# A change to a kernel

A Trainium2 kernel in raw Bass. Each change is traced through the code before it is run; then its result is given, and at the end why.

## The inputs

From the reference program:

~~~python
D_MODEL = 2048
BATCH = 1
SEQ = 256
DEPTH = 2
CHUNK = 64
N_A = DEPTH // 2
N_B = DEPTH - N_A
CONV_WIDTH = 31
SB_HEADS = 16
SB_HEAD_DIM = D_MODEL // SB_HEADS
Q_BLOCK = 128
PEER_HEADS = 8
N_KEYS = 128
N_EXPERTS = N_KEYS * N_KEYS
PEER_TOPK = 16
D_QUERY = 256
D_QHALF = D_QUERY // 2
TOKEN_BLOCK = 128
ALPHA = (2.0 * DEPTH) ** 0.25
DEEPNORM_BETA = (8.0 * DEPTH) ** -0.25
LN_EPS = 1e-5
kernel_name = "yoco_conformer_stickbreaking_peer"
_drawn_inputs = setup_inputs
def setup_inputs(seed: int = 0) -> dict:
    key = jax.random.key(seed)
    ks = jax.random.split(key, 20)
    D = D_MODEL
    f32 = jnp.float32
    nrm = lambda k, shape, scale: jax.random.normal(k, shape, f32) * scale
    return {
        "x": jax.random.normal(ks[0], (BATCH, SEQ, D), f32),
        "conv_w_in": nrm(ks[1], (N_A, D, 2 * D), D ** -0.5),
        "conv_b_in": nrm(ks[2], (N_A, 2 * D), 0.02),
        "conv_w_dw": nrm(ks[3], (N_A, CONV_WIDTH, 1, D), CONV_WIDTH ** -0.5),
        "conv_b_dw": nrm(ks[4], (N_A, D), 0.02),
        "conv_ln_g": 1.0 + nrm(ks[5], (N_A, D), 0.02),
        "conv_ln_b": nrm(ks[6], (N_A, D), 0.02),
        "conv_w_out": nrm(ks[7], (N_A, D, D), D ** -0.5 * DEEPNORM_BETA),
        "conv_b_out": nrm(ks[8], (N_A, D), 0.02),
        "attn_w_kv": jnp.concatenate([
            nrm(ks[9], (D, D), D ** -0.5),
            nrm(ks[10], (D, D), D ** -0.5 * DEEPNORM_BETA)], axis=1),
        "attn_w_q": nrm(ks[11], (N_B, D, D), D ** -0.5),
        "attn_w_o": nrm(ks[12], (N_B, D, D), D ** -0.5 * DEEPNORM_BETA),
        "peer_w_q": nrm(ks[13], (DEPTH, D, PEER_HEADS * D_QUERY), D ** -0.5),
        "peer_sub_keys": nrm(ks[14], (DEPTH, PEER_HEADS, 2, N_KEYS, D_QHALF), D_QHALF ** -0.5),
        "peer_u": nrm(ks[15], (DEPTH, N_EXPERTS, D), D ** -0.5),
        "peer_v": nrm(ks[16], (DEPTH, N_EXPERTS, D), DEEPNORM_BETA),
        "ln_g": 1.0 + nrm(ks[17], (DEPTH, 2, D), 0.02),
        "ln_b": nrm(ks[18], (DEPTH, 2, D), 0.02),
    }
def setup_inputs(seed=0):
    import zlib
    import numpy as np
    out = dict(_drawn_inputs(seed))
    spreads = {}
    factors = {}
    for name, (base, spread) in spreads.items():
        noise = np.random.default_rng([zlib.crc32(name.encode()), seed]).standard_normal(out[name].shape)
        drawn = base * np.exp(spread * noise) if base else spread * noise
        out[name] = __import__('jax').numpy.asarray(drawn.astype(out[name].dtype))
    for name, factor in factors.items():
        out[name] = (out[name] * factor).astype(out[name].dtype)
    return out
~~~

## The kernel

This version passes the check below. Parts that the changes do not touch are left out, as marked.

~~~python
from contextlib import ExitStack
import concourse.bass as bass
from concourse import mybir
F32 = mybir.dt.float32
F32R = mybir.dt.float32r
U32 = mybir.dt.uint32
ALU = mybir.AluOpType
ACT = mybir.ActivationFunctionType
AX_X = mybir.AxisListType.X
P = 128
LN_EPS = 1e-5
TOPK = 16
RING = 4
# ... lines 14 to 34 left out
EARLY_HEADS = 4
def build(nc, x, conv_w_in, conv_b_in, conv_w_dw, conv_b_dw, conv_ln_g, conv_ln_b, conv_w_out, conv_b_out,
          attn_w_kv, attn_w_q, attn_w_o, peer_w_q, peer_sub_keys, peer_u, peer_v, ln_g, ln_b, out):
    _, S, D = x.shape
    KC = D // P
    TB = S // P
# ... lines 41 to 43 left out
    LAYERS, PH, _, NKEY, DQ = peer_sub_keys.shape
    HC = PH * 2
    NEXP = peer_u.shape[1]
    SLOTS = PH * TOPK
# ... lines 48 to 59 left out
    def head_at(h):
        return HEAD_STEPS * h + (PART_STEPS if h >= EARLY_HEADS else 0)
    def part_at(tb, half):
        n = 2 * tb + half
        return HEAD_STEPS * (PH if n else EARLY_HEADS) + PART_STEPS * n
    Q = D // 512
    PANELS = 8
    assert TB == 2 and KC == 16 and Q == 4 and NKEY == P and DQ == P and HC == KC
    P_OUT, P_WQ = 2 * PANELS, [3 * PANELS, 8 * PANELS]
    P_K, P_V, P_Q, P_O = 4 * PANELS, 5 * PANELS, 6 * PANELS, 7 * PANELS
    HALVES = 2 * PANELS
# ... lines 71 to 74 left out
    U_OUT, U_WQ = first_half(P_OUT), [first_half(n) for n in P_WQ]
    U_K, U_V, U_Q, U_O = first_half(P_K), first_half(P_V), first_half(P_Q), first_half(P_O)
    TOKEN_MAJOR = (range(U_OUT, U_OUT + HALVES), range(U_V, U_V + HALVES), range(U_O, U_O + HALVES))
    with ExitStack() as ctx:
        def sb(name, shape, dt=F32):
            return ctx.enter_context(nc.sbuf_tensor(name, shape, dt))
        def sem(name):
            return ctx.enter_context(nc.semaphore(name))
        ps = ctx.enter_context(nc.psum_tensor("ps", [P, 8, 512], F32))
# ... lines 84 to 89 left out
        ring = sb("ring", [P, RING, 2 * D])
        work_at = nc.sbuf_base
        work = sb("work", [P, 20480])
        ident = sb("ident", [P, P])
# ... lines 94 to 111 left out
        logits = sb("logits", [P, PH, TOPK])
        row_j = sb("row_j", [P, 2, SLOTS], U32)
        row_f = sb("row_f", [P, 2, SLOTS])
        gsum = sb("gsum", [P, 2, PH])
        by_slot = sb("by_slot", [P, TB, 3, P])
        row_e = nc.alloc_sbuf_tensor_at("row_e", [P, TB, 2, SLOTS], F32, offset=vec_at)
        x_hi = nc.alloc_sbuf_tensor_at("x_hi", [P, KC, S], F32R, offset=x_chan_at)
        x_lo = nc.alloc_sbuf_tensor_at("x_lo", [P, KC, S], F32R, offset=work_at + 4 * 12288)
# ... lines 120 to 122 left out
        w_hi = nc.alloc_sbuf_tensor_at("w_hi", [P, 2, D], F32R, offset=ring_at + 4 * 2 * 2 * D)
        w_lo = nc.alloc_sbuf_tensor_at("w_lo", [P, 2, D], F32R, offset=ring_at + 4 * 3 * 2 * D)
# ... lines 125 to 156 left out
        q_now = view(0, 8, S)
        key_s = view(2048, TB, HC, TOPK)
        key_i = view(2560, TB, HC, TOPK).bitcast(U32)
        key_f = view(3072, HC, TOPK)
        best_s = view(3328, TB, PH, TOPK)
        best_j = view(3584, TB, PH, TOPK).bitcast(U32)
        score = view(4096, TB, HC * NKEY)
# ... lines 164 to 169 left out
        sk_raw = view(16384, HC, P)
        sk_t = view(8704, HC, P)
# ... lines 172 to 174 left out
        AW = S + P
        att = view(16384, 5, AW)
        soft = view(16384 + 5 * AW, 3, AW)
        consts = sem("consts")
        x_loaded, vec_loaded, bias_loaded = sem("x_loaded"), sem("vec_loaded"), sem("bias_loaded")
        rows_loaded, sk_loaded, stored = sem("rows_loaded"), sem("sk_loaded"), sem("stored")
        panel = [sem(f"panel{i}") for i in range(RING)]
        u_row = [sem(f"u_row{i}") for i in range(U_RING)]
        open_row = [sem(f"open_row{i}") for i in range(OPEN_TILES)]
        g_row = [sem(f"g_row{i}") for i in range(G_RING)]
        v_all = [sem(f"v_all{i}") for i in range(D_RING)]
        v_last = [sem(f"v_last{i}") for i in range(2)]
        vec_t, vec_taken = sem("vec_t"), sem("vec_taken")
        xt_ready, xt_taken = sem("xt_ready"), sem("xt_taken")
        first_sum = sem("first_sum")
        bank_sum = sem("bank_sum")
# ... lines 191 to 196 stand in the diff
        bank_claimed = sem("bank_claimed")
        x_biased, res_placed = sem("x_biased"), sem("res_placed")
        glu_done = sem("glu_done")
        conv_steps = sem("conv_steps")
        ch_stat, ch_steps, ch_act = sem("ch_stat"), sem("ch_steps"), sem("ch_act")
        shifted, squared = sem("shifted"), sem("squared")
        ln_steps = [sem(f"ln_steps{i}") for i in range(4)]
        ln_act = [sem(f"ln_act{i}") for i in range(4)]
        sk_ready, sk_taken = sem("sk_ready"), sem("sk_taken")
        score_ready = sem("score_ready")
        score_taken = sem("score_taken")
        route = [sem(f"route{i}") for i in range(LAYERS)]
        route_exp = sem("route_exp")
        index_copied, pool_tick = sem("index_copied"), sem("pool_tick")
        u_used = sem("u_used")
        dot_x_turned, dot_x_taken = sem("dot_x_turned"), sem("dot_x_taken")
# ... lines 213 to 238 left out
        def landed(n):
            if n < P_OUT:
                return n // RING + 1
            return P_OUT // RING + (n - P_OUT) // 2 + 1
# ... lines 243 to 247 left out
        def half_as(buf, u):
            v = buf[:, u % 2, :]
            return v if any(u in r for r in TOKEN_MAJOR) else v.rearrange("p (c n) -> p c n", c=KC)
        def buffer_free(u):
            return max(IN_HALVES, IN_HALVES + u - 1)
# ... lines 253 to 293 left out
        def _(sp):
# ... lines 295 to 298 left out
            def load_chan(w, n, col):
                sp.dma_start(panel_chan(n % RING), by_columns(w)[:, :, col:col + 256]).then_inc(panel[n % RING], 16)
# ... lines 301 to 306 left out
            def load_keys(layer):
                sp.dma_start(sk_raw, peer_sub_keys[layer].rearrange("h c k d -> k (h c) d")).then_inc(sk_loaded, 16)
            w_in = conv_w_in[0]
            for n in range(RING // 2):
# ... lines 311 to 319 left out
            for n in range(RING // 2, RING):
                load_chan(w_in, n, (n % 2) * D + (n // 2) * 256)
            load_keys(0)
            with sp.Fori(1, 2 * PANELS // RING) as i:
                for s in range(RING):
                    sp.wait_ge(proj, 2 * RING * i + (2 * s - 2 * RING + (2 if s % 2 else 3)))
                    sp.dma_start(panel_chan(s), by_columns(w_in)[:, :, bass.ds(i * 512 + ((s % 2) * D + (s // 2) * 256), 256)]) \
                      .then_inc(panel[s], 16)
            def load_split(w, n, p, token_major=False, col=0):
                local = n - P_OUT
                if local < 2:
                    sp.wait_ge(proj, IN_HALVES - 5 + local)
                elif n >= P_K + 2 or n < P_K:
                    sp.wait_ge(w_split, 2 * (local - 1))
# ... lines 334 to 338 left out
            for p in range(PANELS):
# ... lines 340 to 342 left out
            for p in range(PANELS):
                load_split(peer_w_q[0], P_WQ[0] + p, p)
            def load_v(layer):
# ... lines 346 to 349 left out
                with sp.Fori(0, full) as i:
                    for k in range(D_RING):
                        sp.wait_ge(d_used, i * D_RING + (layer * NKEY + k + 1))
                        sp.dma_start(all_v[:, k, :], rows[bass.ds(i * (D_RING * P) + k * P, P), HALF:D]).then_inc(v_all[k], 16)
# ... lines 354 to 365 left out
            for p in range(PANELS):
                load_split(attn_w_kv, P_K + p, p)
            load_rows(2)
            for p in range(PANELS):
                load_split(attn_w_kv, P_V + p, p, True, D)
            for p in range(PANELS):
                load_split(attn_w_q[0], P_Q + p, p)
            for p in range(PANELS):
# ... lines 374 to 377 left out
            for p in range(PANELS):
                load_split(peer_w_q[1], P_WQ[1] + p, p)
# ... lines 380 to 387 left out
        def _(pool):
# ... lines 389 to 393 left out
            pool.affine_select(ident[:, :], ones[:, :], pattern=[[-1, P]], base=0, channel_multiplier=1,
# ... lines 395 to 401 left out
            pool.tensor_scalar(alpha_ident[:, :], ident[:, :], ALPHA, None, ALU.mult).then_inc(consts, 1)
            def split_half(u):
                pool.wait_ge(w_rounded, u + 1)
                pool.wait_ge(proj, buffer_free(u))
                whole = u in TOKEN_MAJOR[0]
                for q in range(Q):
                    part = slice(q * 512, (q + 1) * 512) if whole else (slice(None), slice(q * Q, (q + 1) * Q))
                    last = pool.tensor_tensor(out=half_as(w_lo, u)[:, part] if whole else half_as(w_lo, u)[:, part[1], :],
                                              in0=raw_half(u)[:, part] if whole else raw_half(u)[:, part[1], :],
                                              in1=(half_as(w_hi, u)[:, part] if whole else half_as(w_hi, u)[:, part[1], :]).bitcast(F32),
                                              op=ALU.subtract)
                last.then_inc(w_split, 1)
            for layer in range(LAYERS):
                pool.wait_ge(w_split, U_WQ[layer])
                def copy_numbers(half, tb, slots, copies):
                    pool.tensor_copy(index_now[:, half, :], index[:, tb, slots]).then_inc(index_copied, 1)
                    pool.wait_ge(index_copied, copies)
                    pool.sem_inc(pool_tick, 1)
                def issue(tile, half, s, landed_in):
                    pool.indirect_dma_start(
                        tile, None, u_tab, bass.IndirectOffsetOnAxis(ap=index_now[:, half, s:s + 1], axis=0)).then_inc(landed_in, 16)
                def gather_tile(half, s, turns, uses):
                    if s in TURNED:
                        pool.wait_ge(u_turned, turns + (2 * TURNED.index(s) + 2))
                    else:
                        pool.wait_ge(u_used, uses + (DOTTED.index(s) + 1))
                    pool.sem_inc(pool_tick, 1)
                    issue(u_tile(s), half, s, u_row[s])
                def gather_group(tb, group, half, i=None, first=0):
                    n = (layer * TB + tb) * GROUPS + group
                    copies = layer * (TB * GROUPS + V_COPIES) + tb * GROUPS + group + 1
                    slot = group * U_RING
                    if i is None:
                        copy_numbers(half, tb, slice(slot, slot + U_RING), copies)
                    else:
                        copy_numbers(half, tb, bass.ds(i * (2 * U_RING) + slot, U_RING), i * 2 + copies)
                    for s in range(first):
                        issue(u_tile(s), half, s, u_row[s])
                    for s in range(first, U_RING):
                        gather_tile(half, s, n * (2 * NT) if i is None else i * (4 * NT) + n * (2 * NT),
# ... lines 442 to 448 stand in the diff
                            issue(first_tile(s), 0, s, first_row(s))
                    if u == HALVES - 2:
                        pool.wait_ge(w_split, U_WQ[layer] + HALVES - 2)
                        for s in range(2, 4):
                            issue(first_tile(s), 0, s, first_row(s))
                pool.wait_ge(w_split, U_WQ[layer] + HALVES)
                for s in range(4, 6):
                    issue(first_tile(s), 0, s, first_row(s))
                pool.wait_ge(proj, 2 * (P_WQ[layer] + PANELS))
                for s in range(6, U_RING):
                    issue(first_tile(s), 0, s, first_row(s))
                gather_group(0, 1, 1, None, OPEN_TILES)
                with pool.Fori(0, GROUPS // 4 - 1) as i:
                    for half in range(2):
                        gather_group(0, 2 + half, half, i)
                for tb, part in ((0, 1), (1, 0), (1, 1)):
                    pool.wait_ge(route[layer], part_at(tb, part) + PART_INDEX)
                    with pool.Fori(0, GROUPS // 4) as i:
# ... lines 467 to 471 left out
                def gather_add(n):
                    pool.wait_ge(g_used, layer * ADDS + n + 1)
                    pool.indirect_dma_start(
                        add_tile(n % G_RING), None, v_tab,
                        bass.IndirectOffsetOnAxis(ap=index_v[:, n % TB, n // TB:n // TB + 1], axis=0)).then_inc(g_row[n % G_RING], 16)
                def gather_tail(j):
                    n = TILES - TAIL + j
                    pool.indirect_dma_start(
                        tail_tile(j), None, v_tab,
                        bass.IndirectOffsetOnAxis(ap=index_v[:, n % TB, n // TB:n // TB + 1], axis=0)).then_inc(tail_row[j], 16)
# ... lines 482 to 502 left out
                def gather_adds(half, first_slot, count, copies, n):
                    pool.tensor_copy(index_add[:, half, :, 0:count], index_v[:, :, first_slot]).then_inc(index_copied, 1)
                    pool.wait_ge(index_copied, copies)
                    pool.sem_inc(pool_tick, 1)
                    for k in range(TB * count):
                        pool.wait_ge(g_used, n + k)
                        pool.sem_inc(pool_tick, 1)
                        pool.indirect_dma_start(
                            add_tile(k), None, v_tab,
                            bass.IndirectOffsetOnAxis(ap=index_add[:, half, k % TB, k // TB:k // TB + 1], axis=0)).then_inc(g_row[k], 16)
                with pool.Fori(opened // 2, LOOP_ADDS // (2 * G_RING)) as i:
                    for half in range(2):
                        gather_adds(half, bass.ds(i * (2 * per) + half * per, per), per, i * 2 + (copied + half + 1),
# ... lines 516 to 522 left out
                if layer == 0:
                    pool.wait_ge(w_split, U_K)
# ... lines 525 to 527 left out
        def _(pe):
            pe.sem_inc(d_used, D_RING)
            pe.sem_inc(u_turned, 2 * NT)
            pe.sem_inc(h_steps, 2)
            pe.sem_inc(set_used, SETS)
            def turn_x(n):
                for tb in range(TB):
                    if n == 0 and tb == 0:
                        pe.wait_ge(x_loaded, 16 * TB)
                    for j in range(KC // 4):
                        if n:
                            pe.wait_ge(ln_steps[n - 1], row_done(n - 1, tb, j))
                        for c in range(4):
                            mm = pe.transpose(ps[:, Q * tb + j, c * P:(c + 1) * P],
                                              x_tok[:, tb, (4 * j + c) * P:(4 * j + c + 1) * P], ident[:, :])
                        mm.then_inc(xt_ready, 1)
            def passes(k, u, hi, lo, cols, x_cols):
                for w, xx in ((w_hi, hi), (w_hi, lo), (w_lo, hi)):
                    yield half_as(w, u)[:, k, cols] if cols is not None else half_as(w, u), xx[:, k, x_cols]
            def multiply_chan(u, j, split_from=None):
                for k in range(KC):
                    if split_from is not None and k % 4 == 0:
                        pe.wait_ge(x_split, split_from + k // 4 + 1)
                    for t, (w, xx) in enumerate(passes(k, u, x_hi, x_lo, slice(0, P), slice(0, S))):
                        mm = pe.matmul(ps[:, j, 0:S], w, xx, start=(k == 0 and t == 0), stop=(k == KC - 1 and t == 2))
                mm.then_inc(proj, 1)
            def split_chan(u0, taken0, split_from):
                with pe.Fori(0, HALVES // 8) as i:
                    for j in range(8):
                        pe.wait_ge(w_split, i * 8 + (u0 + j + 1))
                        pe.wait_ge(chunk_taken, i * 8 + (taken0 + j + 1))
                        multiply_chan(u0 + j, j, None if j else split_from)
            def split_tok(u0, hi, lo, ready, add, bank_free=None):
                def multiply(k, tb):
                    for q in range(Q):
# ... lines 563 to 566 left out
                        for t, (w, xx) in enumerate(passes(k, u0 + k, hi, lo, None, slice(tb * P, (tb + 1) * P))):
                            mm = pe.matmul(ps[:, Q * tb + q, :], xx, w[:, q * 512:(q + 1) * 512],
                                           start=(not add and k == 0 and t == 0), stop=(k == KC - 1 and t == 2),
                                           skip_group_check=True)
                    return mm
                for k in range(KC):
                    pe.wait_ge(w_split, u0 + k + 1)
                    ready(k)
                    mm = multiply(k, 0)
                    if k < KC - 2:
                        multiply(k, 1).then_inc(proj, 1)
                mm.then_inc(first_sum, 1)
                for k in range(KC - 2, KC):
                    multiply(k, 1).then_inc(proj, 1)
            def residual(tb, q):
                return pe.matmul(ps[:, Q * tb + q, :], alpha_ident[:, :], x_tok[:, tb, q * 512:(q + 1) * 512],
                                 start=True, stop=True, skip_group_check=True)
            pe.wait_ge(consts, 9)
            turn_x(0)
            def claim(tb, q):
                ident_16 = ident[:, :].bitcast(mybir.dt.bfloat16)
                pe.matmul(ps[:, Q * tb + q, :], ident_16[:, 0:P], ident_16.unsqueeze(1).to_broadcast([P, 2, 2 * P]),
                          start=True, stop=True, skip_group_check=True).then_inc(bank_claimed, 1)
            def biased(tb, q):
                pe.matmul(ps[:, Q * tb + q, :], ident[:, :], x_tok[:, tb, q * 512:(q + 1) * 512],
                          start=True, stop=True, skip_group_check=True)
            def hidden_bank(i, bank):
                pe.wait_ge(glu_done, i * 4 + (bank + 1))
                for kind in range(2):
# ... lines 596 to 602 left out
                    mm.then_inc(proj, 1)
            def hidden(first, last):
                with pe.Fori(first, last) as i:
                    for bank in range(4):
                        hidden_bank(i, bank)
            pe.wait_ge(xt_taken, KC // 4 * TB)
# ... lines 609 to 611 left out
            pe.wait_ge(xt_taken, KC // 4 * TB)
            pe.transpose(ps[:, 6, 0:nv], vec_raw[0:nv, :], ident[0:nv, 0:nv]).then_inc(vec_t, 1)
            RT = W * KC // 4
            for r in range(4):
                mm = pe.transpose(ps[:, 7, r * RT:(r + 1) * RT], taps_raw[0:RT, r, :], ident[0:RT, 0:RT])
# ... lines 617 to 632 left out
            for n in range(KC):
                if n == 4:
                    pe.wait_ge(glu_done, KC + 4)
                    claim(0, 3)
                pe.wait_ge(shifted, n + 1)
                mm = pe.matmul(ps[:, 7, 0:S], mean_ones, conv[:, n, :], start=(n == 0), stop=(n == KC - 1), skip_group_check=True)
                if n == KC - 1:
                    mm.then_inc(ch_stat, 1)
                pe.wait_ge(squared, n + 1)
                mm = pe.matmul(ps[:, 6, 0:S], mean_ones, squares[:, n, :], start=(n == 0), stop=(n == KC - 1), skip_group_check=True)
            mm.then_inc(ch_stat, 1)
            pe.wait_ge(ch_steps, 2)
            pe.wait_ge(x_biased, 2 * TB)
            biased(1, 3)
            pe.wait_ge(ch_steps, 4)
            biased(1, 2)
            pe.wait_ge(res_placed, 6)
# ... lines 650 to 677 stand in the diff
                    for tb in range(TB):
                        for c in range(2):
                            mm = pe.transpose(ps[:, tb, c * P:(c + 1) * P], row_e[:, tb, c, :], ident[:, :])
                        mm.then_inc(numbers_ready, 1)
                def turn_coef(tb):
                    pe.wait_ge(numbers_taken, (layer + 1) * TB)
                    pe.wait_ge(coef_done, layer * TB + tb + 1)
                    pe.transpose(ps[:, coef_bank(tb), 0:P], coef[:, tb, :], ident[:, :]).then_inc(slot_ready, 1)
                def mix_pair(i, step, off):
                    for b in range(2):
                        n = 2 * off + b + 1
                        pe.wait_ge(hot_ready, i * (2 * step) + (layer * BATCHES + n))
                        pe.wait_ge(mix_taken, i * (2 * step) + (layer * TB * BATCHES + n))
                        for k in range(BATCH):
                            mm = pe.matmul(ps[:, mix_bank(0, b), k * P:(k + 1) * P], hot_2[:, b, k, :], hot_1[:, b, k, :], start=True, stop=True)
                        mm.then_inc(mix_ready, 1)
                def mix_round(i):
# ... lines 695 to 703 left out
                def turn_dot_x(tb):
                    for h in range(2):
                        for c in range(KC // 2):
                            k = h * (KC // 2) + c
                            mm = pe.transpose(turned_banks(h)[:, c, :], x_tok[:, tb, k * P:(k + 1) * P], ident[:, :])
                        mm.then_inc(dot_x_turned, 1)
                    pe.wait_ge(dot_x_taken, 2 * (layer * TB + tb + 1))
                def turned_dots(tb, i, opening=False):
                    base = (layer * TB + tb) * GROUPS
                    for e, s in enumerate(TURNED):
# ... lines 714 to 718 left out
                        for h in range(2):
                            pe.wait_ge(u_taken, i * (2 * NT) + (2 * n + h + 1))
                            for c in range(KC // 2):
                                k = h * (KC // 2) + c
                                mm = pe.transpose(turned_banks(h)[:, c, :], (first_tile if opening else u_tile)(s)[:, k * P:(k + 1) * P], ident[:, :])
                            mm.then_inc(u_turned, 1)
                        pe.wait_ge(h_taken, i * NT + (n + 1))
                        for h in range(2):
                            pe.wait_ge(u_taken, i * (2 * NT) + (2 * n + h + 3))
                            for c in range(KC // 2):
                                mm = pe.matmul(ps[:, 2 + e, 0:P], u_chan[:, h, c, :], x_dot[:, h * (KC // 2) + c, :],
                                               start=(h == 0 and c == 0), stop=(h == 1 and c == KC // 2 - 1), skip_group_check=True)
# ... lines 731 to 733 left out
                with pe.Fori(1, GROUPS) as i:
# ... lines 735 to 740 left out
                with pe.Fori(0, DOUBLE) as i:
# ... lines 742 to 744 left out
                with pe.Fori(2 * DOUBLE, GROUPS) as i:
# ... lines 746 to 752 left out
                with pe.Fori(0, ROUNDS) as i:
# ... lines 754 to 758 left out
                def weigh(row, tile):
                    for tb in range(TB):
                        for q in range(Q // 2, Q):
                            mm = pe.matmul(ps[:, dense_bank(tb, q), :], mix[tb][:, row, :], tile[:, q * 512 - HALF:(q + 1) * 512 - HALF],
                                           start=False, stop=True, skip_group_check=True)
# ... lines 764 to 773 left out
                for m, j in enumerate(TAIL_ORDER[0]):
                    pe.wait_ge(tail_diag, layer * (TAIL // TB) + m + 1)
                    pe.wait_ge(tail_row[j], (layer + 1) * 16)
                    for q in range(Q // 2):
                        mm = pe.matmul(ps[:, q, :], tail_weight(j), tail_tile(j)[:, q * 512:(q + 1) * 512],
                                       start=False, stop=True, skip_group_check=True)
# ... lines 780 to 783 left out
            split_tok(U_V, x_hi, x_lo, lambda k: None, False, lambda b: pe.wait_ge(chunk_taken, 8 + 16 + 8 + b + 1))
            for t in range(-2, HEADS + 3):
                if t + 2 < HEADS:
                    h = t + 2
                    pe.wait_ge(v_taken, Q + h + 1 if h < 2 else 8)
                    pe.wait_ge(w_split, U_Q + h + 1)
                    if h >= 2:
                        pe.wait_ge(chunk_taken, 8 + 32 + h - 1)
                    multiply_chan(U_Q + h, 6 + h % 2)
                if t == HEADS - 1:
                    pe.wait_ge(chunk_taken, 8 + 48)
                    for b in (6, 7):
                        residual(b // Q, b % Q)
                if 0 <= t + 1 < HEADS:
                    h = t + 1
                    pe.wait_ge(chunk_taken, 8 + 32 + h + 1)
# ... lines 800 to 803 left out
                if 0 <= t - 3:
# ... lines 805 to 809 left out
                    pe.matmul(ps[:, b, 0:S], v_tok[:, 0, h * P:(h + 1) * P], att[:, h % 5, 0:S],
                              start=True, stop=False, skip_group_check=True)
                    pe.matmul(ps[:, b, P:S], v_tok[:, 1, h * P:(h + 1) * P], att[:, h % 5, S:AW],
                              start=False, stop=True, skip_group_check=True).then_inc(o_ready, 1)
                if 0 <= t - 1 < HEADS:
# ... lines 815 to 819 left out
                    pe.matmul(ps[:, b, 0:S], tri[:, :], soft[:, h % 3, 0:S], start=True, stop=False, skip_group_check=True)
                    pe.matmul(ps[:, b, P:S], ones[:, :], soft[:, h % 3, S:AW], start=False, stop=True, skip_group_check=True)
                    pe.matmul(ps[:, b, S:AW], tri[:, :], soft[:, h % 3, S:AW], start=True, stop=True,
                              skip_group_check=True).then_inc(rest_ready, 1)
# ... lines 824 to 828 left out
            peer(1)
        @block.scalar
        def _(act):
            act.sem_inc(chunk_taken, 8)
            act.sem_inc(mix_taken, 2)
            act.sem_inc(u_taken, 2)
            act.sem_inc(score_taken, 8)
            def take_x(n, tb):
                for j in range(Q):
                    b = Q * tb + j
                    act.wait_ge(xt_ready, 8 * n + b + 1)
                    to = x_hi if n else x_chan
                    act.activation(to[:, 4 * j:4 * j + 4, tb * P:(tb + 1) * P],
                                   ps[:, b, :].rearrange("p (a b) -> p a b", a=4), ACT.Copy).then_inc(xt_taken, 1)
            def norm(n, tb):
                if tb == 0:
                    act.preload_act_table(ACT.Sqrt)
# ... lines 846 to 856 stand in the diff
                part = logits[:, half * (PH // 2):(half + 1) * (PH // 2), :]
                act.activation(part, part, ACT.Exp).then_inc(route_exp, 1)
            take_x(0, 0)
            take_x(0, 1)
            act.wait_ge(vec_t, 1)
            act.activation(vec[:, :], ps[:, 6, 0:NB_IN + 3 * KC], ACT.Copy).then_inc(vec_taken, 1)
            act.wait_ge(vec_t, 2)
            act.activation(taps[:, :], ps[:, 7, 0:W * KC], ACT.Copy).then_inc(vec_taken, 1)
            act.wait_ge(vec_taken, 2)
            def gate_bias(at):
                return vec[:, bass.ds(at, 1)] if not isinstance(at, int) else vec[:, at:at + 1]
            def gate_of(i, b):
                act.wait_ge(proj, i * 8 + (2 * b + 2))
                act.sem_inc(act_tick, 1)
                act.wait_ge(glu_done, i * 4 + (b + 3))
                act.sem_inc(act_tick, 1)
                act.activation(sig[:, b % 2, :], ps[:, b, S:2 * S], ACT.Sigmoid,
# ... lines 874 to 877 left out
            with act.Fori(0, KC // 4 - 1) as i:
                for b in range(4):
                    gate_of(i, b)
            def place_residual(tb, q):
                act.wait_ge(x_biased, 2 * TB)
                act.wait_ge(bank_claimed, 2 + q + 1 if tb == 0 else q + 1)
                act.activation(ps[:, Q * tb + q, :], x_tok[:, tb, q * 512:(q + 1) * 512], ACT.Copy).then_inc(res_placed, 1)
# ... lines 885 to 896 left out
            for u in range(2):
                round_half(U_OUT + u)
# ... lines 899 to 904 left out
            act.preload_act_table(ACT.Silu)
            def swish(k):
                act.wait_ge(ch_steps, CH_DIVIDED[k // 4])
                act.activation(conv[:, k, :], conv[:, k, :], ACT.Silu, scale=vec[:, NB_IN + KC + k:NB_IN + KC + k + 1],
                               bias=vec[:, NB_IN + 2 * KC + k:NB_IN + 2 * KC + k + 1]).then_inc(ch_act, 1)
                act.wait_ge(ch_act, 2 * k + 2)
                act.activation(x_hi[:, k, :], conv[:, k, :], ACT.Copy).then_inc(ch_act, 1)
            for k in range(4):
                swish(k)
            for u in range(2, HALVES):
                round_half(U_OUT + u)
                if u + 2 < KC:
                    swish(u + 2)
            def peer(layer):
                norm(2 * layer, 0)
                for u in range(2):
                    round_half(U_WQ[layer] + u)
# ... lines 922 to 945 stand in the diff
                        act.activation(by_slot[:, tb, 0:2, :], ps[:, tb, 0:2 * P].rearrange("p (a b) -> p a b", a=2), ACT.Copy) \
                           .then_inc(numbers_taken, 1)
                def gelu_of(tb):
                    n = layer * TB + tb
                    act.wait_ge(u_used, ND * (1 + (n + 1) * GROUPS))
                    act.wait_ge(h_taken, NT * (1 + (n + 1) * GROUPS))
                    act.activation(coef[:, tb, :], coef[:, tb, :], ACT.Gelu).then_inc(gelu_done, 1)
                def take_coef(tb):
                    act.wait_ge(slot_ready, layer * TB + tb + 1)
                    act.activation(by_slot[:, tb, 2, :], ps[:, coef_bank(tb), 0:P], ACT.Copy).then_inc(slot_taken, 1)
                def take_pair(i, step, off, b):
                    act.wait_ge(mix_ready, i * (2 * step) + (layer * BATCHES + 2 * off + b + 1))
                    act.activation(mix[0][:, :, bass.ds(i * (2 * BATCH * step) + (2 * off + b) * BATCH, BATCH)],
                                   ps[:, mix_bank(0, b), :].rearrange("p (k a) -> p a k", k=BATCH), ACT.Copy).then_inc(mix_taken, 1)
                def take_round(i, b):
                    act.wait_ge(set_used, i * SETS + (SETS + layer * ROUNDS * SETS + 2 * b + 2))
                    act.activation(mix[1][:, :, bass.ds(i * (2 * BATCH) + b * BATCH, BATCH)],
                                   ps[:, mix_bank(1, b), :].rearrange("p (k a) -> p a k", k=BATCH), ACT.Copy).then_inc(mix_taken, 1)
                def weigh_hot(i, step, off, b):
                    for k in range(BATCH):
                        last = act.activation(hot_1[:, b, k, :], hot_1[:, b, k, :], ACT.Copy,
                                              scale=by_slot[:, 0, 2, bass.ds(i * (2 * BATCH * step) + ((2 * off + b) * BATCH + k), 1)])
                    last.then_inc(hot_ready, 1)
                def take_dot_x(tb):
                    for h in range(2):
                        act.wait_ge(dot_x_turned, 2 * (layer * TB + tb) + h + 1)
                        act.activation(x_dot[:, h * (KC // 2):(h + 1) * (KC // 2), :], turned_banks(h), ACT.Copy).then_inc(dot_x_taken, 1)
                def take_turned(tb, i):
                    for e in range(NT):
                        n = (layer * TB + tb) * GROUPS * NT + e
                        for h in range(2):
                            act.wait_ge(u_turned, i * (2 * NT) + (2 * NT + 2 * n + h + 1))
                            act.sem_inc(act_tick, 1)
                            act.wait_ge(h_steps, i * (2 * NT) + (2 * n + h + 1))
                            act.sem_inc(act_tick, 1)
                            act.activation(u_chan[:, h, :, :], turned_banks(h), ACT.Copy).then_inc(u_taken, 1)
                take_dot_x(0)
                with act.Fori(0, 4) as i:
                    take_turned(0, i)
                exp_of(layer, 0, 1)
                with act.Fori(4, 9) as i:
                    take_turned(0, i)
                exp_of(layer, 1, 0)
                with act.Fori(9, 12) as i:
                    take_turned(0, i)
                exp_of(layer, 1, 1)
                with act.Fori(12, GROUPS) as i:
# ... lines 993 to 1009 left out
                with act.Fori(0, DOUBLE) as i:
# ... lines 1011 to 1013 left out
                with act.Fori(2 * DOUBLE, GROUPS) as i:
# ... lines 1015 to 1017 left out
                act.activation(ps[:, 7, 0:P], iota_f[:, :], ACT.Copy).then_inc(iota_copied, 1)
# ... lines 1019 to 1021 left out
                def weigh_set(i, m):
                    act.wait_ge(set_made, i * SETS + (layer * ROUNDS * SETS + m + 1))
                    for k in range(PAIR):
                        last = act.activation(hot_set[:, m, 0, k, :], hot_set[:, m, 0, k, :], ACT.Copy,
                                              scale=by_slot[:, 1, 2, bass.ds(i * (SETS * PAIR) + (m * PAIR + k), 1)])
# ... lines 1027 to 1033 left out
                with act.Fori(0, 1) as i:
                    weigh_round(i, True)
                with act.Fori(1, ROUNDS) as i:
                    weigh_round(i, False)
                with act.Fori(ROUNDS - 1, ROUNDS) as i:
                    take_round(i, 1)
                act.wait_ge(d_used, D_RING + (layer + 1) * NKEY)
                for j in TAIL_ORDER[0]:
                    slot = (TILES - TAIL + j) // TB
                    act.activation(tail_weight(j), ident[:, :], ACT.Copy, scale=coef[:, 0, slot:slot + 1]).then_inc(tail_diag, 1)
                norm(2 * layer + 1, 0)
                if layer == 0:
                    take_x(2, 0)
                    for u in range(2):
                        round_half(U_K + u)
# ... lines 1049 to 1051 left out
            for u in range(U_K + 2, U_Q + 2):
                round_half(u)
                c = u - 2
                if c < U_V:
                    act.wait_ge(proj, IN_HALVES + c + 1)
                    act.activation(k_t[:, c - U_K, :], ps[:, c % 8, 0:S], ACT.Copy).then_inc(chunk_taken, 1)
                elif c == U_Q - 1:
                    act.wait_ge(first_sum, 2)
                    for b in (0, 1, 2, 3, 6, 7, 4, 5):
                        if b == 6:
                            act.wait_ge(proj, 2 * P_Q)
                        act.activation(v_tok[:, b // Q, (b % Q) * 512:(b % Q + 1) * 512], ps[:, b, :], ACT.Copy).then_inc(v_taken, 1)
            act.preload_act_table_set("natural_log_exp_and_others")
            for t in range(-1, HEADS + 3):
                if t + 3 < HEADS + 2:
                    round_half(U_Q + t + 3)
                if t + 1 < HEADS:
                    h = t + 1
                    act.wait_ge(proj, IN_HALVES + U_Q + h + 1)
                    act.activation(q_t[:, h, :], ps[:, 6 + h % 2, 0:S], ACT.Copy, scale=SCALE).then_inc(chunk_taken, 1)
# ... lines 1072 to 1075 left out
                if 0 <= t - 3:
                    h = t - 3
                    act.wait_ge(o_ready, h + 1)
                    act.activation(o_hi[:, h, :], ps[:, 4 + h % 2, 0:S], ACT.Copy).then_inc(o_copied, 1)
# ... lines 1080 to 1085 left out
                if t + 1 < HEADS:
# ... lines 1087 to 1090 left out
                    act.activation(att[:, h % 5, :], ps[:, h % 2, 0:AW], ACT.Copy).then_inc(z_copied, 1)
            for u in range(2, HALVES):
                round_half(U_O + u)
            peer(1)
        @block.vector
        def _(dve):
            dve.sem_inc(u_used, ND)
            dve.sem_inc(h_taken, NT)
            dve.sem_inc(g_used, G_RING)
            dve.sem_inc(glu_done, 4)
# ... lines 1101 to 1110 left out
            def column(at):
                return vec[:, bass.ds(at, 1)] if not isinstance(at, int) else vec[:, at:at + 1]
# ... lines 1113 to 1116 left out
            def chunk_of(i, b):
                return conv[:, bass.ds(i * 4 + b, 1), :].rearrange("p a b -> p (a b)")
            def taps_of(i, b):
                dve.tensor_copy(tap_c[:, b % 2, :], taps_by[:, :, bass.ds(i * 4 + b, 1)].rearrange("p w c -> p (w c)")) \
# ... lines 1121 to 1139 left out
            def convolve(first, last):
                with dve.Fori(first, last) as i:
# ... lines 1142 to 1165 left out
            def split_half(u):
                dve.wait_ge(w_rounded, u + 1)
                dve.wait_ge(proj, buffer_free(u))
                dve.tensor_tensor(out=half_as(w_lo, u), in0=raw_half(u), in1=half_as(w_hi, u).bitcast(F32),
                                  op=ALU.subtract).then_inc(w_split, 1)
# ... lines 1171 to 1192 left out
            def conv_low(k):
                dve.wait_ge(ch_act, 2 * k + 3)
                dve.tensor_tensor(out=conv_lo[:, k, :], in0=conv[:, k, :], in1=x_hi[:, k, :].bitcast(F32),
# ... lines 1196 to 1206 left out
            for u in range(2, HALVES):
# ... lines 1208 to 1253 left out
            def route_keys(layer, h):
                dve.wait_ge(score_taken, 8 + HC * layer + 2 * h + 2)
# ... lines 1256 to 1266 left out
            HH, HS = PH // 2, SLOTS // 2
            def part_numbers(layer, tb, half):
# ... lines 1269 to 1280 left out
                key_rows = slice(half * (HC // 2), (half + 1) * (HC // 2))
                dve.tensor_copy(key_f[:, key_rows, :], key_i[:, tb, key_rows, :]).then_inc(done, 1)
                dve.wait_ge(done, at + 6)
            def part_key(layer, tb, half, c):
# ... lines 1285 to 1287 left out
                keys = key_f[:, half * (HC // 2):(half + 1) * (HC // 2), :].rearrange("p (h c) k -> p h c k", c=2)
# ... lines 1289 to 1315 left out
            def x_low(n, tb):
                for j in range(Q):
                    b = Q * tb + j
                    dve.wait_ge(xt_taken, 8 * n + b + 1)
                    part = (slice(None), slice(4 * j, 4 * j + 4), slice(tb * P, (tb + 1) * P))
                    dve.tensor_tensor(out=x_lo[part], in0=ps[:, b, :].rearrange("p (a b) -> p a b", a=4),
                                      in1=x_hi[part].bitcast(F32), op=ALU.subtract).then_inc(x_split, 1)
            def peer(layer):
                def sublayer_sum(tb, q):
# ... lines 1325 to 1328 left out
                    else:
                        dve.wait_ge(proj, 2 * P_WQ[layer])
# ... lines 1331 to 1342 left out
                def take_dot(tb, e, steps, slot):
                    dve.wait_ge(h_steps, steps)
                    block = ps[:, 2 + e, 0:P]
                    dve.scalar_tensor_tensor(out=block, in0=block, scalar=1.0, in1=ident[:, :],
                                             op0=ALU.mult, op1=ALU.mult, accum_out=coef[:, tb, slot]).then_inc(h_taken, 1)
                def dots(tb, first, last):
                    base = (layer * TB + tb) * GROUPS
                    with dve.Fori(first, last) as i:
                        for s in range(U_RING):
                            if s in TURNED:
                                e = TURNED.index(s)
                                take_dot(tb, e, i * (2 * NT) + (2 * ((base - 1) * NT + e) + 4), bass.ds(i * U_RING + s - U_RING, 1))
                            else:
                                dot(tb, u_tile(s), u_row[s], i * 16 + row_at(layer, tb, s), bass.ds(i * U_RING + s, 1))
# ... lines 1357 to 1393 left out
                for h in range(EARLY_HEADS):
# ... lines 1395 to 1400 left out
                for h in range(EARLY_HEADS, PH - 2):
                    route_keys(layer, h)
                    route_pairs(layer, h)
                opening_dots(0, 0, RING)
                route_keys(layer, PH - 2)
                opening_dots(0, RING, U_RING)
                route_pairs(layer, PH - 2)
                dots(0, 1, 2)
                route_keys(layer, PH - 1)
                dots(0, 2, 3)
                route_pairs(layer, PH - 1)
# ... lines 1412 to 1461 left out
                with dve.Fori(0, turns) as i:
                    for m in range(G_RING):
                        n = FIRST_ADDS + m
                        k = n % G_RING
                        add(g_row[k], add_tile(k), n % TB,
                            (i * 16 + (layer * uses[k] + n // G_RING + 1) * 16, i * G_RING + (G_RING + layer * ADDS + n - 1)),
                            bass.ds(i * (G_RING // TB) + n // TB, 1))
# ... lines 1469 to 1485 left out
            dve.wait_ge(w_split, U_K + 2)
# ... lines 1487 to 1526 left out
            for u in range(2, HALVES):
# ... lines 1528 to 1545 left out
~~~

## The check

Each version is built for the chip and then run in the instruction-level simulator with its race detector on. The run must end, and the outputs must be finite and agree with the reference within bounds. A version can fail by a data race, a semaphore race, a deadlock, NaN or inf, wrong values, a read of memory that it has not written, or a refusal by the build. The simulator fills memory that was never written with NaN and refuses most reads of bytes that still belong to an earlier tile.

## Change 1, to the kernel above

~~~diff
--- before.py
+++ after.py
@@ -191,6 +191,7 @@
         x_split = sem("x_split")
         conv_split, o_split = sem("conv_split"), sem("o_split")
         w_rounded, w_split = sem("w_rounded"), sem("w_split")
+        w_hi_used = sem("w_hi_used")
         proj = sem("proj")
         chunk_taken = sem("chunk_taken")
         sig_ready = sem("sig_ready")
@@ -442,7 +443,7 @@
                                     n * ND if i is None else i * (2 * ND) + n * ND)
                 for u in range(HALVES):
                     split_half(U_WQ[layer] + u)
-                    if u == HALVES - 4:
+                    if u == HALVES - 3:
                         pool.wait_ge(route[layer], part_at(0, 0) + PART_INDEX)
                         copy_numbers(0, 0, slice(0, U_RING), layer * (TB * GROUPS + V_COPIES) + 1)
                         for s in range(2):
@@ -650,28 +651,61 @@
             split_tok(U_OUT, x_hi, conv_lo, lambda k: pe.wait_ge(conv_split, k + 1), True)
             def peer(layer):
                 turn_x(1 + 2 * layer)
-                pe.wait_ge(sk_loaded, 16 * (layer + 1))
-                for j in range(HC // 4):
-                    pe.wait_ge(x_split, 16 * layer + j + 1)
-                    for c in range(4):
-                        mm = pe.transpose(ps[:, j, c * P:(c + 1) * P], sk_raw[:, 4 * j + c, :], ident[:, :])
-                    mm.then_inc(sk_ready, 1)
-                pe.wait_ge(sk_taken, 4 * (layer + 1))
-                with pe.Fori(0, PANELS // RING) as i:
-                    for s in range(RING):
-                        for m in range(2):
-                            j = 2 * s + m
-                            pe.wait_ge(w_split, i * 8 + (U_WQ[layer] + j + 1))
-                            pe.wait_ge(score_taken, i * 8 + (HC * layer + j + 1))
-                            multiply_chan(U_WQ[layer] + j, j, None if j else 16 * layer + Q)
-                        for m in range(2):
-                            j = 2 * s + m
-                            pe.wait_ge(chunk_taken, i * 8 + (8 + 48 * layer + j + 1))
-                            for tb in range(TB):
-                                mm = pe.matmul(ps[:, j, S + tb * P:S + (tb + 1) * P], q_now[:, j, tb * P:(tb + 1) * P],
-                                               sk_t[:, bass.ds(i * 8 + j, 1), :].rearrange("p a b -> p (a b)"),
-                                               start=True, stop=True)
-                            mm.then_inc(score_ready, 1)
+                def turn_keys():
+                    pe.wait_ge(sk_loaded, 16 * (layer + 1))
+                    for j in range(HC // 4):
+                        pe.wait_ge(x_split, 16 * layer + Q + j + 1)
+                        for c in range(4):
+                            mm = pe.transpose(ps[:, Q + j, c * P:(c + 1) * P], sk_raw[:, 4 * j + c, :], ident[:, :])
+                        mm.then_inc(sk_ready, 1)
+                def head_scores(h):
+                    if h == 0:
+                        pe.wait_ge(sk_taken, 4 * (layer + 1))
+                    for m in range(2 * h, 2 * h + 2):
+                        pe.wait_ge(chunk_taken, 8 + 48 * layer + m + 1)
+                        for tb in range(TB):
+                            mm = pe.matmul(ps[:, m % 8, S + tb * P:S + (tb + 1) * P], q_now[:, m % 8, tb * P:(tb + 1) * P],
+                                           sk_t[:, m, :], start=True, stop=True)
+                        mm.then_inc(score_ready, 1)
+                def query_product(m, k, w, xx, start=False, stop=False):
+                    return pe.matmul(ps[:, m % 8, 0:S], half_as(w, U_WQ[layer] + m)[:, k, :], xx[:, k, :], start=start, stop=stop,
+                                     skip_group_check=True)
+                def first_query_half():
+                    pe.wait_ge(w_rounded, U_WQ[layer] + 1)
+                    for k in range(KC):
+                        if k % 4 == 0:
+                            pe.wait_ge(xt_taken, 8 * (1 + 2 * layer) + Q + k // 4 + 1)
+                        query_product(0, k, w_hi, x_hi, start=(k == 0))
+                    pe.wait_ge(w_split, U_WQ[layer] + 1)
+                    for k in range(KC):
+                        query_product(0, k, w_lo, x_hi)
+                    for k in range(KC):
+                        if k % 4 == 0:
+                            pe.wait_ge(x_split, 16 * layer + Q + k // 4 + 1)
+                        mm = query_product(0, k, w_hi, x_lo, stop=(k == KC - 1))
+                    mm.then_inc(w_hi_used, 1)
+                    pe.sem_inc(proj, 1)
+                def query_half(m):
+                    pe.wait_ge(w_rounded, U_WQ[layer] + m + 1)
+                    pe.wait_ge(score_taken, HC * layer + m + 1)
+                    if m == Q:
+                        pe.wait_ge(sk_taken, 4 * (layer + 1))
+                    for k in range(KC):
+                        query_product(m, k, w_hi, x_hi, start=(k == 0))
+                        mm = query_product(m, k, w_hi, x_lo)
+                        if k == 3 and m % 2 == 0:
+                            head_scores(m // 2 - 1)
+                    mm.then_inc(w_hi_used, 1)
+                    pe.wait_ge(w_split, U_WQ[layer] + m + 1)
+                    for k in range(KC):
+                        mm = query_product(m, k, w_lo, x_hi, stop=(k == KC - 1))
+                    mm.then_inc(proj, 1)
+                first_query_half()
+                query_half(1)
+                turn_keys()
+                for m in range(2, HALVES):
+                    query_half(m)
+                head_scores(PH - 1)
                 pe.wait_ge(score_taken, 8 + HC * (layer + 1))
                 def turn_numbers():
                     pe.wait_ge(route[layer], part_at(1, 1) + PART_INDEX)
@@ -846,11 +880,12 @@
                 v = lnv[:, tb, :]
                 act.wait_ge(ln_steps[n], norm_at(n, tb) + 6 - early_banks(n))
                 act.activation(v[:, 1:2], v[:, 0:1], ACT.Sqrt).then_inc(ln_act[n], 1)
-            def round_half(u):
+            def round_half(u, whole_half_used=True):
                 if u % 2 == 0:
                     n = P_OUT + u // 2
                     act.wait_ge(panel[n % 2], 16 * landed(n))
-                act.wait_ge(proj, buffer_free(u))
+                if whole_half_used:
+                    act.wait_ge(proj, buffer_free(u))
                 act.activation(half_as(w_hi, u), raw_half(u), ACT.Copy).then_inc(w_rounded, 1)
             def exp_of(layer, tb, half):
                 act.wait_ge(route[layer], part_at(tb, half) + PART_LOGITS)
@@ -922,24 +957,34 @@
                 take_x(1 + 2 * layer, 0)
                 norm(2 * layer, 1)
                 take_x(1 + 2 * layer, 1)
-                for j in range(4):
-                    act.wait_ge(sk_ready, 4 * layer + j + 1)
-                    act.activation(sk_t[:, 4 * j:4 * j + 4, :], ps[:, j, :].rearrange("p (a b) -> p a b", a=4),
-                                   ACT.Copy).then_inc(sk_taken, 1)
-                for c in range(0, HC, 2):
-                    for m in range(c, c + 2):
-                        act.wait_ge(proj, 2 * P_WQ[layer] + m + 1)
-                        if m >= 8:
-                            act.wait_ge(score_ready, HC * layer + m - 7)
-                        act.activation(q_now[:, m % 8, :], ps[:, m % 8, 0:S], ACT.Copy).then_inc(chunk_taken, 1)
-                        if m + 2 < HALVES:
-                            round_half(U_WQ[layer] + m + 2)
-                    for m in range(c, c + 2):
+                def take_keys():
+                    for j in range(4):
+                        act.wait_ge(sk_ready, 4 * layer + j + 1)
+                        act.activation(sk_t[:, 4 * j:4 * j + 4, :], ps[:, Q + j, :].rearrange("p (a b) -> p a b", a=4),
+                                       ACT.Copy).then_inc(sk_taken, 1)
+                def take_scores(h):
+                    for m in range(2 * h, 2 * h + 2):
                         act.wait_ge(score_ready, HC * layer + m + 1)
                         act.activation(score[:, :, m * NKEY:(m + 1) * NKEY],
                                        ps[:, m % 8, S:2 * S].rearrange("p (t k) -> p t k", t=TB), ACT.Copy).then_inc(score_taken, 1)
-                    if c == 2 * EARLY_HEADS:
+                def round_query_half(m):
+                    act.wait_ge(w_hi_used, HALVES * layer + m - 1)
+                    act.wait_ge(w_split, U_WQ[layer] + m - 1)
+                    round_half(U_WQ[layer] + m, False)
+                for m in range(HALVES):
+                    if m and m % 2 == 0:
+                        take_scores(m // 2 - 1)
+                    if m + 2 < HALVES:
+                        round_query_half(m + 2)
+                    act.wait_ge(proj, 2 * P_WQ[layer] + m + 1)
+                    if m >= 8:
+                        act.wait_ge(score_ready, HC * layer + m - 7)
+                    act.activation(q_now[:, m % 8, :], ps[:, m % 8, 0:S], ACT.Copy).then_inc(chunk_taken, 1)
+                    if m == 1:
+                        take_keys()
+                    if m == HALVES - 4:
                         exp_of(layer, 0, 0)
+                take_scores(PH - 1)
                 def take_numbers():
                     for tb in range(TB):
                         act.wait_ge(numbers_ready, layer * TB + tb + 1)
~~~

### Trace

1. Hunks in order.
- A new semaphore, `w_hi_used`.
- Pool: the first two opening gathers move from after split 12 to after split 13 of a query projection.
- PE: key transposes move from banks 0..3 to banks 4..7 and come after query half 1. The `Fori` becomes unrolled halves 0..15, and head scores are issued inside the next even half. Half 0 has its own product order and raises `proj` through `pe.sem_inc`.
- Act: `round_half` can skip its `proj` wait.
- Act: `sk_t` is copied from banks 4..7 after half 1, rounding moves ahead of the query copy, and `exp_of(layer, 0, 0)` moves to m = 12.

2. Can rounding overwrite `w_hi` in use? Half m writes slot m%2. `round_query_half(m)` waits `w_hi_used` >= 16·layer + m-1, raised by the last `w_hi` product of half m-2. It also waits `w_split` >= U_WQ+m-1, so Pool's read for half m-2 is over. For m = 2 the values are 1 and U_WQ+1; for m = 15 they are 14 and U_WQ+14. Both readers of the slot are covered. Halves 0 and 1 still wait on `buffer_free`.

3. `w_lo`: Pool's `split_half(u)` keeps `pe.wait_ge`'s counterpart `pool.wait_ge(proj, buffer_free(u))`, IN_HALVES+u-1, meaning half u-2 is complete. In `query_half` the `proj` increment sits on the last `w_lo` matmul. Half 0 differs: `mm.then_inc(w_hi_used, 1)` then `pe.sem_inc(proj, 1)`.

4. Is that `sem_inc` a completion signal? The Trainium skill's PSUM page says a sequencer-only increment can fire while the matmul is in flight. Two readers matter.
- Act at m = 0 runs `round_query_half(2)` first, which waits `w_hi_used` >= 16·layer+1. That increment is on half 0's final matmul, and matmuls complete in program order. Only then does Act read bank 0.
- Pool's split of half 2 first waits `w_rounded` >= U_WQ+3, and that rounding followed the same `w_hi_used` wait.

Neither depends on the bare increment for data. Earlier `proj` increments were already seen by DVE (`dve.wait_ge(proj, 2 * P_WQ[layer])`) before the norm that `turn_x` awaits. The next one is half 1's last matmul. Values therefore arrive in order.

5. `x_hi` in half 0. `xt_taken` >= 8(1+2·layer)+4+k//4+1, for layer 0: 13, 14, 15, 16. These are the copies of banks 4..7, chunks 4j..4j+3 of tb 1; tb 0 was copied earlier on Act's FIFO. For layer 1 the values are 29..32. `x_lo` products wait `x_split` >= 16·layer+5..8, which covers both token blocks. `w_lo` products follow `w_split` >= U_WQ+1.

6. Bank 0 at half 0's first matmul. `x_low` on DVE reads `ps[:, b, :]` for b = 0..7. Previously bank 0 waited on `x_split` >= 16·layer+1 in the key transposes. Now the first write waits only on `w_rounded` and `xt_taken` >= 8n+5. Does this imply DVE has read bank 0? Bank 4's copy follows its transpose, which waits `ln_steps[n - 1]` for `row_done(n - 1, 1, 0)`, a DVE step of token block 1's norm. If `x_low(n, 0)` stands before that step in the DVE stream, its strict FIFO orders the read. The DVE order lies in left-out lines. Act's printed order is `take_x(.., 0)`, `norm(.., 1)`, `take_x(.., 1)`, which fits `x_low` of block 0 between the norms but does not prove it. This remains the open point.

7. Bank 1 (half 1) and later: half 0 already waited `x_split` up to 16·layer+8, so every bank has been read by DVE. `turn_keys` writes banks 4..7 behind `x_split` 16·layer+5..8. `query_half(4)` waits `sk_taken` >= 4(layer+1), so Act has left banks 4..7. Banks 0..3 no longer carry keys, so the removed early wait takes nothing from them.

8. Accumulation groups. `query_half(m)` leaves its group in bank m%8 open at k = 3 while `head_scores` writes banks (m-2)%8 and (m-1)%8, columns S..2S. For m = 8: open bank 0, score banks 6 and 7. No `start=True` lands in the open bank; the query columns of the scored banks are complete and copied (`chunk_taken` >= 8+48·layer+m+1 per half). Bank reuse: half 8 waits `score_taken` >= 16·layer+9, preset 8, so score 0 has been copied; half 15 needs 16, score 7.

9. `q_now` slot m%8: the m >= 8 copy waits `score_ready` >= 16·layer+m-7, so the score matmul of m-8 is finished. `sk_t`, 8704..10752, is clear of `q_now` (0..2048), `score` (4096..8192) and `sk_raw` (16384..18432). `head_scores(0)` waits `sk_taken`, and every later score follows it.

10. Deadlock, first trips. Act m = 0 rounds half 2 after half 0's products; m = 1 rounds half 3 after half 1's `w_hi` products, copies, then `take_keys` awaits PE's `turn_keys`, next after half 1. Act m = 2 awaits scores 0 and 1, issued inside half 2, which needs only rounding 2 and copies 0 and 1. Rounding 4 then awaits half 2's `w_hi` part and split 2; split 2 awaits `proj` of half 0. It advances.

11. Middle and last. Act m = 12: take head 5, round 14 (needs half 12's `w_hi` part and split 12; panel 7 loads once `w_split` >= U_WQ+12), copy 12, then exp. Pool stops for the route index only after split 13, which needs rounding 13 from Act m = 11. Exp thus needs nothing from behind Pool's stop, and the early-part scores, heads 0..3, were taken by m = 8. Act m = 14 takes head 6 from half 14; m = 15 rounds nothing; `take_scores(7)` meets `head_scores(7)`. The total is 16 for `proj`, `w_hi_used`, `chunk_taken` and `score_taken`.

12. Opening gathers. Tiles 0 and 1 are issued later than before relative to splits, while tiles 2, 3 and 4, 5 keep `w_split` waits of +14 and +16, and the last keep the final `proj` wait. Delaying a write adds no overlap with earlier users of its bytes. The three products per k are still all formed: hi·hi, hi·lo and lo·hi, only in another order, so values move by rounding alone.

13. Weighing: no fault follows from printed lines. The riskiest new access is half 0's write of bank 0 against DVE's `x_low` read, closed by `row_done(n - 1, 1, 0)` behind bank 4's copy only if DVE lowers block 0 before finishing block 1's norm. Act's order makes that likely. A data race there is the main alternative; the forecast is a pass.

Verdict before the run: it passes the check (chance of passing: 73 in 100).

### Result

The version passed the check. It also gave the right result on a Trainium2 chip.

## Why change 1 passed

A near version failed with a data race:

~~~text
RaceCondition: Single-core race (core 0)
WRITE(w_hi_55) without proper synchronization with prior op READ(w_hi_55) which is Pool instruction #19, but this WRITE is only synchronized with Pool instructions through #18.
Prior Instruction I-409 :  PL TensorTensor wait:S[proj]>=48 out=[dt.float32r@w_lo_56_set+2048:[[4096, 128], [1, 512]]] in=[dt.float32@ring_set+128:[[16384, 128], [256, 4], [1, 128]], dt.float32@w_hi_55_set+2048:[[4096, 128], [1, 512]]] op=AluOpType.subtract 
[cut]
~~~

From that version to this one:

~~~diff
--- before.py
+++ after.py
@@ -970,4 +970,5 @@
                 def round_query_half(m):
                     act.wait_ge(w_hi_used, HALVES * layer + m - 1)
+                    act.wait_ge(w_split, U_WQ[layer] + m - 1)
                     round_half(U_WQ[layer] + m, False)
                 for m in range(HALVES):
~~~

The riskiest place is reuse of `w_hi`. Before the change, `act.wait_ge(proj, buffer_free(u))` let Act round half m only after every product of half m-2. Those products included `w_lo`, which waited on `w_split`, so Pool had finished reading `w_hi`.

`round_half(U_WQ[layer] + m, False)` skips that wait. From half 1 on, `w_hi_used` covers only PE's reads of the half that it counts. `query_half` raises it before `pe.wait_ge(w_split, U_WQ[layer] + m + 1)`, so it says nothing about Pool's read of half m. The added `act.wait_ge(w_split, U_WQ[layer] + m - 1)` covers Pool's read, because `last.then_inc(w_split, 1)` sits on the last of its four subtractions.

Without that line the checker reported a write to `w_hi` unordered with Pool #19. That subtraction reads `w_hi_55_set+2048`, slot 1, and waits for `proj` >= 48. This is `buffer_free` for half 1 of layer 0, one below the 49 that half 0 completes. The writer is not named; likely it is Act's rounding of half 3. Half 2 was already safe: `first_query_half` waits for split 0 before its last `w_hi` products.

The deciding rule comes from the code and the message: a buffer with two readers on different engines needs both finished before it is overwritten. The version also gave the right result on the chip.

The trace in hindsight. The forecast was right. Step 2 decided it: it named both readers of the slot and the wait for each, with values 1 and U_WQ+1 at m = 2, 14 and U_WQ+14 at m = 15, in layer 0. The near version's race is exactly the case its `w_split` half closes. One statement is too narrow: step 10 says that half 2 needs only rounding 2 and copies 0 and 1, but `head_scores(0)` inside it also waits `sk_taken` >= 4(layer+1), as step 9 says. Act's `take_keys` at m = 1 stands before its wait for those scores, so the conclusion of no deadlock holds. Step 13 ranked bank 0 against `x_low` as the riskiest access rather than this one. Step 6 rested on left-out DVE lines and a guess about their order; the pass shows that the checker found no race there, while the ordering line itself stays unprinted.

To carry over. When a wait on full completion of a buffer's use is replaced by an earlier semaphore from one reader, list every other engine that reads the buffer and find the wait that covers each; here Pool's subtraction read `w_hi` as well as PE.
